# A change to a kernel

A Trainium2 kernel in raw Bass. Each change is traced through the code before it is run; then its result is given, and at the end why.

## The inputs

From the reference program:

~~~python
D_MODEL = 1024
BATCH = 1
SEQ = 512
DEPTH = 1
DA_HEADS = 8
DA_DH = 64
DA_QK = DA_HEADS * 2 * DA_DH
DA_V = DA_HEADS * 2 * DA_DH
DA_QBLOCK = 128
ROPE_THETA = 10000.0
GDN_HEADS = 8
GDN_DK = 128
GDN_DV = 128
GDN_QK = GDN_HEADS * GDN_DK
GDN_VW = GDN_HEADS * GDN_DV
GDN_CONV_DIM = 2 * GDN_QK + GDN_VW
CONV_K = 5
GDN_CHUNK = 64
N_EXPERTS = 16
EXPERT_FF = 2048
CAP_FACTOR = 2
NORM_EPS = 1e-6
IN_WIDTH = 2 * DA_QK + DA_V + GDN_CONV_DIM + GDN_VW + 4 * GDN_HEADS + 2 * D_MODEL
CHUNK = 64
Q_BLOCK = 128
A_HEADS = 4
A_HEAD_DIM = 128
A_WIDTH = A_HEADS * A_HEAD_DIM
A_KV_RANK = 128
IDX_HEADS = 8
IDX_DIM = 64
TOPK_MAX = 256
B_HEADS = 4
B_KEY_DIM = 128
B_VAL_DIM = 128
B_WIDTH = B_HEADS * B_VAL_DIM
B_FORGET = B_HEADS * B_KEY_DIM
D_MIX = A_WIDTH + B_WIDTH
REL_BUCKETS = 32
REL_MAX_DIST = 256
DEEPNORM_ALPHA = (2.0 * DEPTH) ** 0.25
DEEPNORM_BETA = (8.0 * DEPTH) ** -0.25
LN_EPS = 1e-5
RMS_EPS = 1e-6
D_IN_PROJ = int(sum(n for _, n in _SPLITS))
def setup_inputs(seed=0):
    out = dict(first_inputs(seed))
    for name, value in second_inputs(seed + 1).items():
        if name != "x":
            out[name + "_2"] = value
    return out
def setup_inputs(seed=0):
    import zlib
    import numpy as np
    out = dict(_drawn_inputs(seed))
    spreads = {}
    factors = {'gdn_norm_w': 5.323,
     'lambda_q1': 5.717,
     'lambda_k1': 8.0,
     'subln_w': 4.576,
     'norm2_w': 4.173,
     'norm_f_w': 2.734,
     'w_uk_2': 3.175,
     'kv_norm_g_2': 8.0,
     'rel_bias_2': 8.0,
     'lb_logits_2': 4.594,
     'hgrn_norm_g_2': 5.81,
     'ln_b_2': 2.87}
    for name, (base, spread) in spreads.items():
        noise = np.random.default_rng([zlib.crc32(name.encode()), seed]).standard_normal(out[name].shape)
        drawn = base * np.exp(spread * noise) if base else spread * noise
        out[name] = __import__('jax').numpy.asarray(drawn.astype(out[name].dtype))
    for name, factor in factors.items():
        out[name] = (out[name] * factor).astype(out[name].dtype)
    return out
~~~

## The kernel

This version passes the check below. Parts that the changes do not touch are left out, as marked.

~~~python
import math
from contextlib import ExitStack
import numpy as np
import concourse.bass as bass
from concourse import mybir
F32 = mybir.dt.float32
ALU = mybir.AluOpType
ACT = mybir.ActivationFunctionType
AX = mybir.AxisListType.X
P = 128
S = 512
NT = S // P
D = 1024
KD = D // P
HEADS = 8
# ... lines 16 to 18 left out
NE = 16
FF = 2048
CAP = 2 * S // NE
SLAB = 4096
QA, KA, VA, QKVG, ZG, AB = 0, 1024, 2048, 3072, 6144, 7168
GATE_A, GATE_G = 7200, 8224
A_Q, A_CKV, A_IQ, A_IK, A_IW, A_GATE, B_Q, B_F, B_I, B_GATE = 0, 512, 640, 1152, 1216, 1224, 1736, 2248, 2760, 3272
LEVELS = [1, 2, 4, 8, 16, 32, 64]
NL = len(LEVELS)
# ... lines 28 to 31 left out
REL = 640
# ... lines 33 to 40 left out
def shape_table():
# ... lines 42 to 59 left out
    rel = np.arange(REL) - 511
# ... lines 61 to 69 left out
class Chain:
    def __init__(self, eng, own, counts):
        self.eng, self.own, self.counts = eng, own, counts
    def __call__(self, ins, sem=None, last=True):
        sem = self.own if sem is None else sem
        ins.then_inc(sem, 1)
        key = id(sem)
        self.counts[key] = self.counts.get(key, 0) + 1
        if last:
            self.eng.wait_ge(sem, self.counts[key])
def build(nc, io):
    ctx = ExitStack()
    counts = {}
# ... lines 83 to 89 stand in the diff
            for s_ in spent:
                pool.sem_clear(s_)
                counts.pop(id(s_), None)
            cleared.extend(spent)
            spent.clear()
# ... lines 95 to 101 left out
        X = sb("X", NT * D)
        HT = sb("HT", KD * S)
        SL = [sb(f"SL{i}", SLAB) for i in range(4)]
        R12 = sb("R12", 2 * SLAB)
        R = [None, R12[:, 0:SLAB], R12[:, SLAB:2 * SLAB]] + [sb(f"R{i}", SLAB) for i in range(3, 7)]
        wab_ = sb("wab", KD * 32)
# ... lines 108 to 120 left out
        stat = take(32)
# ... lines 122 to 127 left out
        decs = take(64)
        gl = take(64)
# ... lines 130 to 134 left out
        PS = [ctx.enter_context(nc.psum_tensor(f"PS{i}", [P, 512], F32)) for i in range(8)]
        dve_link, act_link, pool_link = sem("dve_link"), sem("act_link"), sem("pool_link")
# ... lines 137 to 144 left out
        def rsqrt(a, out, sums, scale, done, factor=0, eps=0):
# ... lines 146 to 163 left out
        proj_done, proj_evac, raw_turned, rope_done = sem("proj_done"), sem("proj_evac"), sem("raw_turned"), sem("rope_done")
# ... lines 165 to 170 left out
        qT = R[1][:, :].rearrange("p (h s) -> p h s", h=HEADS)
        kT = R[3][:, :].rearrange("p (h s) -> p h s", h=HEADS)
# ... lines 173 to 177 left out
        NQK = 2 * HEADS
# ... lines 179 to 181 left out
        SEVEN = 7
# ... lines 183 to 192 left out
        NST = 5
# ... lines 194 to 197 left out
        st_sum, st_t, st_done, st_act, st_dve = [sem(n) for n in ("st_sum", "st_t", "st_done", "st_act", "st_dve")]
# ... lines 199 to 202 left out
        with nc.Block() as block:
            @block.sync
            def _(sp):
# ... lines 206 to 248 left out
            def _(pool):
# ... lines 250 to 264 left out
            def _(pe):
# ... lines 266 to 335 left out
            def _(act):
# ... lines 337 to 383 left out
            def _(dve):
                v = V()
                def scale(t):
# ... lines 387 to 418 left out
                for i in range(NST):
# ... lines 420 to 424 left out
                    dve.wait_ge(st_done, SEVEN * i + M6 + 1)
# ... lines 426 to 429 left out
                    dve.wait_ge(st_done, SEVEN * i + M7 + 1)
# ... lines 431 to 433 left out
                    dve.wait_ge(st_done, SEVEN * i + M5 + 1)
                    v(tt(to[1, 1], bank_a, seventh, ALU.add), st_dve)
                    dve.wait_ge(st_done, SEVEN * i + M4 + 1)
                    v(tt(to[1, 0], bank_b, one_, ALU.add), st_dve)
                    dve.wait_ge(st_done, SEVEN * i + M3 + 1)
                    v(tt(to[0, 1], bank_a, sixth, ALU.add), st_dve)
# ... lines 440 to 469 stand in the diff
                def scores(n):
# ... lines 471 to 479 stand in the diff
                    pe.wait_ge(pd_ready, n + 1)
                    if n >= 1:
                        pe.wait_ge(pT_ready, n)
                    for c in range(NT):
                        m = pe.transpose(PS[4][:, c * P:(c + 1) * P], p0[n % NB][:, c * P:(c + 1) * P], ident)
                    m.then_inc(pT_done, 1)
                def pv(n):
                    h, t = n // NT, n % NT
                    pe.wait_ge(pT_ready, n + 1)
                    if t == 0 and h >= 2:
                        pe.wait_ge(rstd2, h - 1)
# ... lines 491 to 493 left out
                    m.then_inc(pv_done, 1)
# ... lines 495 to 520 left out
                pe.wait_ge(wab_in, 16)
                pe.wait_ge(pT_ready, NU)
                for t in range(NT):
                    for k in range(KD):
                        m = pe.matmul(PS[4][:, t * 32:(t + 1) * 32], hT[:, k, t * P:(t + 1) * P], wab[:, k, :],
                                      start=(k == 0), stop=(k == KD - 1))
                    if t == 0:
                        sums(HEADS - 1)
                m.then_inc(ab_done, 1)
# ... lines 530 to 536 stand in the diff
                        act.wait_ge(pv_done, n - 1)
                    a(nc.scalar.activation(pT[n % 2].rearrange("p c q -> p (c q)"), PS[4][:, :], ACT.Copy), pT_ready)
                def conv_raw(f):
                    act.wait_ge(cf_done, f + 1)
                    a(nc.scalar.activation(xr[f], PS[5][:, :], ACT.Copy), cf_evac)
                def square(h):
                    act.wait_ge(oT_evac, h + 1)
                    if h >= 2:
                        act.wait_ge(norm_done, h - 1)
                    a(nc.scalar.activation(nrm[h % 2], oaT[:, h, :], ACT.Square), sq_ready)
                def norm(h):
                    act.wait_ge(ss_done, h + 1)
                    rsqrt(a, nrm[h % 2], PS[6 + h % 2][:, :], 1.0 / P, rstd2, LN_SUB)
                for n in range(NU):
                    act.wait_ge(max_ready, n + 1)
                    if n >= NB:
# ... lines 553 to 559 stand in the diff
                        evac(n - 2)
                    if n % 4 == 3:
                        conv_raw(n // 4)
                    if n >= 8 and n % 4 == 0:
                        square(n // 4 - 2)
# ... lines 565 to 572 left out
                act.wait_ge(ab_done, 1)
                a(nc.scalar.activation(stat128, PS[4][:, 0:128], ACT.Copy), ab_evac)
            @block.vector
            def _(dve):
                v = V()
                def maxes(n):
# ... lines 579 to 585 stand in the diff
                    v(nc.vector.tensor_copy(oaT[:, h, :], PS[6 + h % 2][:, :]), oT_evac)
                def norm(h):
                    dve.wait_ge(rstd2, h + 1)
                    o = oaT[:, h, :]
                    v(nc.vector.scalar_tensor_tensor(o, o, sublnc, nrm[h % 2], ALU.mult, ALU.mult), norm_done)
                maxes(0)
                for n in range(NU):
# ... lines 593 to 595 left out
                    dve.wait_ge(exp_done, n + 1)
# ... lines 597 to 613 left out
        sq = [R[6][:, 1536 + i * S:2048 + i * S] for i in range(2)]
        p3_done, conv_done, silu_done, sq3, ss3, rstd3, qk_norm, tr3, tr3_evac = [
            sem(n) for n in ("p3_done", "conv_done", "silu_done", "sq3", "ss3", "rstd3", "qk_norm", "tr3", "tr3_evac")]
# ... lines 617 to 637 left out
        with nc.Block() as block:
            @block.gpsimd
            def _(pool):
                clear_spent(pool)
            @block.sync
            def _(sp):
# ... lines 644 to 647 left out
            def _(pe):
# ... lines 649 to 708 left out
            def _(act):
# ... lines 710 to 747 left out
            def _(dve):
# ... lines 749 to 809 left out
        E4 = {n: sem("d_" + n) for n in names}
# ... lines 811 to 845 left out
        with nc.Block() as block:
            @block.sync
            def _(sp):
# ... lines 849 to 864 left out
            def _(pe):
# ... lines 866 to 889 left out
                def more(n, i):
# ... lines 891 to 904 left out
                    for k in range(KD):
                        m_ = pe.matmul(extra_bank(i)[:, :], piece[m % 2][:, k, :], src[:, k, :], start=(k == 0), stop=(k == KD - 1))
# ... lines 907 to 1042 left out
            def _(act):
# ... lines 1044 to 1092 left out
            def _(pool):
# ... lines 1094 to 1126 left out
            def _(dve):
# ... lines 1128 to 1227 left out
        gate5, merge5, m5, out5 = [sem(n) for n in ("gate5", "merge5", "m5", "out5")]
        q_sum, q_t, q_done, q_act, q_dve = [sem(n) for n in ("q_sum", "q_t", "q_done", "q_act", "q_dve")]
# ... lines 1230 to 1255 left out
        NPAIR = NE // 2
# ... lines 1257 to 1270 left out
        E6 = {n: sem("r_" + n) for n in names}
        names = ("xg", "xc", "selw", "st", "stc", "used", "half", "silu", "h", "tp_done", "tp_evac", "y", "o_done", "o_free")
        E7 = {n: sem("e_" + n) for n in names}
        w_gate, w_up, w_down = io["w_gate"][0], io["w_up"][0], io["w_down"][0]
        RING = [R[1], R[2], R[3], SL[3], SL[2], SL[0], SL[1], R[6]]
        NR = len(RING)
        PER = 12
        DOWN = (0, 2, 1, 3)
        ring_in = [sem(f"ring_in{i}") for i in range(NR)]
# ... lines 1280 to 1282 left out
        PROJ2 = [("b_f", B_F), ("b_q", B_Q), ("a_iq", A_IQ), ("b_i", B_I), ("a_q", A_Q), ("a_gate", A_GATE), ("b_gate", B_GATE)]
        MISC = P + 64 + 8
        wm = R[3][:, 0:KD * MISC].rearrange("p (k n) -> p k n", k=KD)
        nfrow = R[1][:, 0:D]
        consts_in = sem("consts_in")
# ... lines 1288 to 1290 left out
        kvrow = stat128
        def load2(eng, i):
            name, c0 = PROJ2[i]
            load_slab(eng, i % 2, w2[:, c0:c0 + 512], 512)
# ... lines 1295 to 1300 stand in the diff
                w, rows, f0 = (w_gate, w_up)[part // 4], 256, part % 4 * 256
            else:
                w, rows, f0 = w_down, 512, DOWN[part - 8] * 512
            src = w[x, f0:f0 + rows, :].rearrange("(p k) n -> p (k n)", p=P)
            if NR <= r < NR + 4:
                for k in range(2):
                    eng.wait_ge(*((E7["used"], r - NR + 1) if k else (E7["half"], r - NR + 1)))
                    cols = slice(k * 2 * D, (k + 1) * 2 * D)
                    eng.dma_start(RING[r % NR][:, cols], src[:, cols]).then_inc(ring_in[r % NR], 16)
                return
            if r < NE * PER - 1:
                eng.dma_start(RING[r % NR][:, :], src).then_inc(ring_in[r % NR], 16)
                return
            for k in range(4):
                eng.dma_start(RING[r % NR][:, k * D:(k + 1) * D], src[:, k * D:(k + 1) * D]).then_inc(slab_in[4 + k], 16)
# ... lines 1316 to 1320 left out
        with nc.Block() as block:
            @block.sync
            def _(sp):
                halves = lambda src, n: src[:, n * 512:(n + 1) * 512]
                sp.dma_start(wr, io["w_router"][0].rearrange("(k p) e -> p k e", p=P)).then_inc(E6["wr"], 16)
                for slot, src in ((5, halves(w_in[:, GATE_G:GATE_G + D], 1)), (6, halves(wpg, 0)), (4, halves(wpg, 1)),
# ... lines 1327 to 1329 left out
                    elif slot == 0:
                        sp.wait_ge(E4["og_ready"], HEADS)
                    elif slot == 1:
                        sp.wait_ge(q_done, 2 * SEVEN)
                    w5.append((slot, load_slab(sp, slot, src, 512)))
                sp.dma_start(x3, io["x"][0].rearrange("(t p) d -> p t d", p=P)).then_inc(x_in, 16)
                for r in range(NE * PER):
                    if r == 0:
                        sp.wait_ge(q_done, NQ * SEVEN)
                    elif r == 2:
                        sp.dma_start(n2row, io["norm2_w"].to_broadcast([P, D])).then_inc(E6["n2"], 16)
                    elif r == 4:
                        sp.wait_ge(merge5, KD)
                    elif r == 5:
                        sp.wait_ge(m5, 2 * NT)
# ... lines 1345 to 1365 stand in the diff
                sub = nc.gpsimd.tensor_tensor
                for i in range(NQ):
                    slot, (sm, val) = w5[i]
                    w = slab(slot)
                    t1_, t2_ = wsum5[i // 2]
                    pool.wait_ge(sm, val)
                    if i % 2:
                        pool.wait_ge(q_done, SEVEN * (i - 1) + M5 + 1)
                    elif i:
                        pool.wait_ge(E4["og_ready"], HEADS)
                    g(sub(t1_, w[:, KLO, HI], w[:, KLO, LO], ALU.subtract), q_t)
                    g(sub(t2_, w[:, KHI, HI], t1_, ALU.subtract), q_t)
                    g(sub(w[:, KLO, HI], w[:, KHI, HI], w[:, KLO, HI], ALU.subtract), q_t)
# ... lines 1379 to 1384 stand in the diff
                    pe.wait_ge(E4["sq4"], h + 1)
                    if h >= 4:
                        pe.wait_ge(E4["rstd4"], h - 3)
                    pe.matmul(PS[4 + h % 4][:, :], ones, nt[:, h, :], start=True, stop=True).then_inc(E4["ss4"], 1)
                def product(i, p):
# ... lines 1390 to 1393 left out
                    if p == M1:
                        pe.wait_ge(sm, val)
                        if i >= 2:
                            pe.wait_ge(q_dve, dve5(i - 2, "12"))
                            pe.wait_ge(E4["og_ready"], HEADS)
# ... lines 1399 to 1452 left out
                def logits(t):
                    if t == 0:
                        pe.wait_ge(E6["wrn"], 1)
                    pe.wait_ge(E6["low"], t + 1)
                    pe.wait_ge(E6["t_evac"], t + 1)
# ... lines 1458 to 1460 left out
                    m.then_inc(E6["lg_done"], 1)
                for t in range(NT):
                    out_proj(2 * t)
                    if t:
                        turn_x(t - 1)
                    out_proj(2 * t + 1)
                    if t:
# ... lines 1468 to 1473 stand in the diff
                m.then_inc(E6["affT"], 1)
                pe.wait_ge(E6["keep"], 1)
                for t in range(NT):
                    m = pe.transpose(PS[4][:, t * NE:(t + 1) * NE], posT[:, t * P:(t + 1) * P], ident[0:NE, 0:NE])
                m.then_inc(E6["pos"], 1)
                def first_gather(j, k):
                    pe.wait_ge(E6["sel"], 1)
# ... lines 1481 to 1484 left out
                def gather(q, hf):
                    pe.wait_ge(E6["sel"], q + 1)
# ... lines 1487 to 1497 left out
                def wide(banks, x, part):
                    toks = slice(x % 2 * CAP, (x % 2 + 1) * CAP)
                    for j in range(4):
# ... lines 1501 to 1504 left out
                        for k in range(2):
                            first, last = j == 0 and k == 0, j == 3 and k == 1
# ... lines 1507 to 1522 left out
                def down(x, n):
# ... lines 1524 to 1534 left out
                    for k in range(4):
                        hk = HTE[:, c0 + k, half * CAP:(half + 1) * CAP]
                        first, last = n == 0 and k == 0, n == 3 and k == 3
# ... lines 1538 to 1579 left out
            def _(act):
# ... lines 1581 to 1588 left out
                def first(i):
# ... lines 1590 to 1617 left out
                nc.scalar.preload_act_table_set("natural_log_exp_and_others")
                for t in range(NT):
                    act.wait_ge(out5, 2 * t + 2)
                    a(nc.scalar.activation(junk2, x3[:, t, :], ACT.Square, accum_out=stat[:, t:t + 1]))
                    act.wait_ge(E6["t_done"], 2 * t + 2)
# ... lines 1623 to 1628 stand in the diff
                def gathered(q, hf):
                    act.wait_ge(E7["xg"], 2 * q + hf + 7)
                    nc.scalar.activation(XC[q % 2][:, 4 * hf:4 * hf + 4, :], OB[hf][:, :].rearrange("p (k n) -> p k n", k=4),
                                         ACT.Copy).then_inc(E7["xc"], 1)
                for c in range(KD):
                    act.wait_ge(E7["xg"], c + 1)
                    nc.scalar.activation(XC[0][:, c, :], first_bank(c), ACT.Copy).then_inc(E7["xc"], 1)
                for x in range(NE):
                    for j in range(2):
                        act.wait_ge(E7["used"], PER * x + 4)
# ... lines 1639 to 1647 left out
            def _(dve):
# ... lines 1649 to 1729 left out
                dve.wait_ge(E6["n2"], 16)
                dve.wait_ge(E6["wr"], 16)
                v(tt(wr, wr, bc(norm2c, NE), ALU.mult), E6["wrn"])
                for t in range(NT):
                    for n in range(2):
                        u = 2 * t + n
                        xs = x3[:, t, n * 512:(n + 1) * 512]
                        dve.wait_ge(m5, u + 1)
                        v(tt(xs, xs, PS[u % 4][:, :], ALU.add), out5)
                    dve.wait_ge(E6["t_done"], 2 * t + 1)
                    v(nc.vector.tensor_copy(hT[:, 0:4, t * P:(t + 1) * P], PS[4][:, :].rearrange("p (k n) -> p k n", k=4)), E6["low"])
# ... lines 1741 to 1746 stand in the diff
                v(tt(lg3, lg3, bc(stat[:, 0:4], NE), ALU.subtract), E6["lgm"])
                dve.wait_ge(E6["exp"], 1)
                v(nc.vector.reduce_sum(stat[:, 4:8], lg3, AX))
                v(nc.vector.reciprocal(stat[:, 4:8], stat[:, 4:8]))
                v(tt(aff3, lg3, bc(stat[:, 4:8], NE), ALU.mult), E6["aff"])
                dve.wait_ge(E6["affT"], 1)
# ... lines 1753 to 1759 left out
                dve.wait_ge(E6["pos"], 1)
# ... lines 1761 to 1769 left out
                for q in range(NPAIR):
# ... lines 1771 to 1773 left out
                    for e in range(2):
# ... lines 1775 to 1781 left out
                        dve.wait_ge(E7["used"], PER * x + 12)
# ... lines 1783 to 1785 left out
                        if e == 0:
                            dve.wait_ge(E7["st"], q + 1)
                            nc.vector.tensor_copy(STc, OB[0][:, :].rearrange("p (t n) -> p t n", t=NT)).then_inc(E7["stc"], 1)
                    if q == NPAIR - 1:
                        break
                    for n in range(2 * NT):
                        t, half = n // 2, n % 2
# ... lines 1793 to 1863 stand in the diff
                    load2(sp, i)
                    if i == 2:
                        for h in range(4):
                            sp.wait_ge(E10["fr"], h + 1)
                            sp.dma_start(scratch[h].rearrange("(p u) -> p u", p=P), frow[:, h, :]).then_inc(E10["out"], 16)
                        sp.wait_ge(E10["out"], 64)
                        for h in range(4):
                            skew = scratch[h, P - 1:P - 1 + P * (REL - 1)].rearrange("(p u) -> p u", p=P)[:, 0:512]
                            sp.dma_start(bias_m[:, h, :], skew).then_inc(E10["in"], 16)
                sp.wait_ge(E12["t"], 4)
                sp.dma_start(w_uv, io["w_uv_2"][0].rearrange("h r v -> r h v")).then_inc(E9["wuv"], 16)
                for n in range(2):
                    sp.wait_ge(E9["p"], UNIT[("a_gate", "b_gate")[n], 3] + 1)
                    sp.dma_start(wo_half[n], wo2[:, n * 512:(n + 1) * 512].rearrange("(k p) n -> p k n", p=P)).then_inc(wo_in[n], 16)
                sp.wait_ge(E10["in"], 64)
# ... lines 1879 to 1884 stand in the diff
                g(nc.gpsimd.memset(c16(resets)[:, :, 0:1], 0.0), E12["reset"])
                for i in range(1, NL + 1):
                    s_ = LEVELS[i - 1]
                    lower = blocks(FB[i % 2], s_)[:, :, 0:s_]
                    pool.wait_ge(E12["F"], i)
                    g(nc.gpsimd.tensor_tensor(lower, lower, blocks(kk, s_)[:, :, 0:s_], ALU.mult), E12["K"])
                pool.wait_ge(E12["e"], 2)
                g(nc.gpsimd.tensor_tensor(kk, kk, FB[1], ALU.mult), E12["kd"])
                pool.wait_ge(E12["Q"], NL)
                g(nc.gpsimd.tensor_tensor(bq, bq, FB[0], ALU.mult), E12["qe"])
                clear_spent(pool)
            @block.tensor
            def _(pe):
# ... lines 1898 to 1903 left out
                def turn_tile(t):
                    pe.wait_ge(E8["x"], t + 1)
                    if t == 3:
                        pe.wait_ge(E8["t_evac"], 1)
                    for k in range(KD):
                        m = pe.transpose(pair(t + 1)[k // 4][:, k % 4 * P:(k % 4 + 1) * P], x3[:, t, k * P:(k + 1) * P], ident)
                        if k % 4 == 3:
                            m.then_inc(E8["t_done"], 1)
                def latent(t):
                    if t == 0:
                        pe.wait_ge(consts_in, 128)
                    pe.wait_ge(E8["t_evac"], t + 1)
                    if t == 3:
                        pe.wait_ge(E8["high"], 1)
                    for k in range(KD):
# ... lines 1919 to 1924 stand in the diff
                turn_tile(1)
                latent(0)
                turn_tile(2)
                latent(1)
# ... lines 1929 to 1931 left out
                def turn_ik():
                    pe.wait_ge(E8["free"], 2)
                    for t in range(NT):
                        m = pe.transpose(PS[2][0:64, t * P:(t + 1) * P], iktok[:, t, :], ident)
                    m.then_inc(E9["ikt"], 1)
# ... lines 1937 to 2029 left out
                for n, (i, name, j) in enumerate(UNITS):
# ... lines 2031 to 2057 left out
                    if n == SUMS:
                        for h in range(4):
                            sums(h)
                    for m in dots_after(n):
                        index_dot(m)
            @block.scalar
            def _(act):
                a = A()
                def tile(t):
                    act.wait_ge(E8["add"], 2 * t + 2)
                    a(nc.scalar.activation(junk, x3[:, t, :], ACT.Square, accum_out=stat[:, t:t + 1]))
                    rsqrt(a, stat[:, 8 + t:9 + t], stat[:, t:t + 1], 1.0 / D, E8["rstd"])
                def take_tile(t):
                    for hf in range(2 if t < 3 else 1):
                        act.wait_ge(E8["t_done"], 2 * t + hf + 1)
                        a(nc.scalar.activation(hT[:, 4 * hf:4 * hf + 4, t * P:(t + 1) * P],
# ... lines 2074 to 2177 left out
            def _(dve):
                v = V()
                tt, ts, stt = nc.vector.tensor_tensor, nc.vector.tensor_scalar, nc.vector.scalar_tensor_tensor
                def add_pair(t):
                    for half in range(2):
                        xs = x3[:, t, half * 512:(half + 1) * 512]
                        dve.wait_ge(E8["o_done"], 2 * t + half + 1)
                        v(tt(xs, xs, pair(t)[half][:, :], ALU.add), E8["add"])
# ... lines 2186 to 2191 stand in the diff
                scale(0)
                add_pair(2)
                scale(1)
                add_pair(3)
                scale(2)
                scale(3)
                dve.wait_ge(E8["t_done"], 8)
                v(nc.vector.tensor_copy(hT[:, 4:8, 3 * P:4 * P], pair(4)[1][:, :].rearrange("p (k s) -> p k s", k=4)), E8["high"])
# ... lines 2200 to 2202 left out
                dve.wait_ge(E9["lbe"], 1)
# ... lines 2204 to 2217 left out
                def diff(i):
                    s_ = LEVELS[i - 1]
                    b_, f_ = blocks(bb, s_), blocks(FB[i % 2], s_)
# ... lines 2221 to 2223 left out
                def add(i):
# ... lines 2225 to 2230 left out
                    s_ = LEVELS[i - 1]
# ... lines 2232 to 2250 left out
                def weigh(n):
                    t, h = ITEMS[n]
                    W = (t + 1) * P
                    sc = score[t - 1][:, 0:W]
# ... lines 2255 to 2260 left out
                def choose(t, r0=0, r1=TOPK // 8):
                    W = (t + 1) * P
                    sc = score[t - 1][:, 0:W]
# ... lines 2264 to 2270 left out
                def queries(i):
                    s_ = LEVELS[i - 1]
# ... lines 2273 to 2288 left out
                last = c16(bb)[:, :, P - 1:P].to_broadcast([P, 16, P])
# ... lines 2290 to 2301 left out
                    v(nc.vector.tensor_copy(OGl[:, :, c * P:(c + 1) * P], PS[2 + c % 2][:, :].rearrange("p (h t) -> p h t", h=4)), E12["oe"])
# ... lines 2303 to 2307 left out
                        sem_ = E12["S"] if h == 3 else None
# ... lines 2309 to 2343 left out
        with nc.Block() as block:
            @block.sync
            def _(sp):
# ... lines 2347 to 2355 left out
            def _(pe):
# ... lines 2357 to 2428 left out
            def _(act):
                a = A()
                nc.scalar.preload_act_table_set("natural_log_exp_and_others")
                def evac(n):
# ... lines 2433 to 2476 left out
            def _(dve):
# ... lines 2478 to 2540 left out
def kernel(**inputs):
# ... lines 2542 to 2546 left out
    io = {name: nc.dram_tensor(name, a.shape, mybir.dt.from_np(a.dtype), kind="ExternalInput").ap()
          for name, a in arrays.items()}
    io["scratch"] = nc.dram_tensor("scratch", [4, P * REL], F32, kind="Internal").ap()
    io["out"] = nc.dram_tensor("y", [1, S, D], F32, kind="ExternalOutput").ap()
# ... lines 2551 to 2553 left out
~~~

## The check

Each version is built for the chip and then run in the instruction-level simulator with its race detector on. The run must end, and the outputs must be finite and agree with the reference within bounds. A version can fail by a data race, a semaphore race, a deadlock, NaN or inf, wrong values, a read of memory that it has not written, or a refusal by the build. The simulator fills memory that was never written with NaN and refuses most reads of bytes that still belong to an earlier tile.

## Change 1, to the kernel above

~~~diff
--- before.py
+++ after.py
@@ -83,7 +83,7 @@
     with ctx:
         def sb(name, cols):
             return ctx.enter_context(nc.sbuf_tensor(name, [P, cols], F32))
-        spent, cleared = [], []
+        spent, cleared, clean = [], [], []
         def sem(name):
             return cleared.pop(0) if cleared else ctx.enter_context(nc.semaphore(name))
         def clear_spent(pool):
@@ -440,30 +440,31 @@
                 dve.wait_ge(lam_exp, 1)
                 v(nc.vector.tensor_tensor(lam[:, 0:1], lam[:, 2:3], lam[:, 3:4], ALU.subtract))
                 v(nc.vector.tensor_scalar(lam[:, 0:1], lam[:, 0:1], LAMBDA_INIT, None, ALU.add))
-        oaT = R[5][:, :].rearrange("p (h s) -> p h s", h=HEADS)
-        r6 = R[6]
-        NB = 3
-        p0 = [r6[:, i * 512:(i + 1) * 512] for i in range(NB)]
-        p1 = [r6[:, (NB + i) * 512:(NB + i + 1) * 512] for i in range(NB)]
-        pT = [r6[:, 3072:3584].rearrange("p (c q) -> p c q", c=NT), r6[:, 3584:4096].rearrange("p (c q) -> p c q", c=NT)]
-        score_done, max_ready, exp_done, pd_ready, pT_done, pT_ready, pv_done, oT_evac = (
-            sem("score_done"), sem("max_ready"), sem("exp_done"), sem("pd_ready"), sem("pT_done"),
-            sem("pT_ready"), sem("pv_done"), sem("oT_evac"))
-        rstd2 = sem("rstd2")
-        sq_ready, ss_done, norm_done = sem("sq_ready"), sem("ss_done"), sem("norm_done")
-        NU = HEADS * NT
-        NEAR = 8
-        xr = [X[:, i * S:(i + 1) * S] for i in range(NEAR)]
-        nrm = [R[2][:, i * 512:(i + 1) * 512] for i in range(2)]
-        cf_done, cf_evac, wab_in, ab_done, ab_evac = [sem(n) for n in ("cf_done", "cf_evac", "wab_in", "ab_done", "ab_evac")]
-        wab = wab_[:, :].rearrange("p (k n) -> p k n", k=KD)
-        with nc.Block() as block:
+            oaT = R[5][:, :].rearrange("p (h s) -> p h s", h=HEADS)
+            r6 = R[6]
+            NB = 3
+            p0 = [r6[:, i * 512:(i + 1) * 512] for i in range(NB)]
+            p1 = [r6[:, (NB + i) * 512:(NB + i + 1) * 512] for i in range(NB)]
+            pT = [r6[:, 3072:3584].rearrange("p (c q) -> p c q", c=NT), r6[:, 3584:4096].rearrange("p (c q) -> p c q", c=NT)]
+            score_done, max_ready, exp_done, pd_ready, pT_done, pT_ready, pv_done, oT_evac = (
+                sem("score_done"), sem("max_ready"), sem("exp_done"), sem("pd_ready"), sem("pT_done"),
+                sem("pT_ready"), sem("pv_done"), sem("oT_evac"))
+            rstd2 = sem("rstd2")
+            sq_ready, ss_done, norm_done = sem("sq_ready"), sem("ss_done"), sem("norm_done")
+            NU = HEADS * NT
+            NEAR = 8
+            xr = [X[:, i * S:(i + 1) * S] for i in range(NEAR)]
+            nrm = [R[2][:, i * 512:(i + 1) * 512] for i in range(2)]
+            cf_done, cf_evac, wab_in, ab_done, ab_evac = [sem(n) for n in ("cf_done", "cf_evac", "wab_in", "ab_done", "ab_evac")]
+            wab = wab_[:, :].rearrange("p (k n) -> p k n", k=KD)
             @block.sync
             def _(sp):
                 sp.dma_start(wab, w_in[:, AB:AB + 32].rearrange("(k p) n -> p k n", p=P)).then_inc(wab_in, 16)
                 for g in range(8, 12):
                     if g >= 10:
                         sp.wait_ge(cf_done, 4 * (g - 9))
+                    else:
+                        sp.wait_ge(st_done, SEVEN * (g - 4))
                     load_slab(sp, g % 4, w_in[:, g * 512:(g + 1) * 512], 512)
             @block.tensor
             def _(pe):
@@ -471,9 +472,14 @@
                     h, t = n // NT, n % NT
                     if n >= 2:
                         pe.wait_ge(exp_done, n - 1)
+                    elif n:
+                        pe.wait_ge(st_dve, 5 * NST)
+                    else:
+                        pe.wait_ge(rope_done, NQK)
+                        pe.wait_ge(st_dve, 5 * (NST - 1))
                     for m_ in range(2):
                         rows_ = slice(64 * m_, 64 * m_ + 64)
-                        m = pe.matmul(PS[2 * (n % 2) + m_][:, :], qT[rows_, h, t * P:(t + 1) * P], kT[rows_, h, :],
+                        m = pe.matmul(PS[2 * ((n + 1) % 2) + m_][:, :], qT[rows_, h, t * P:(t + 1) * P], kT[rows_, h, :],
                                       start=True, stop=True)
                     m.then_inc(score_done, 1)
                 def turn(n):
@@ -530,7 +536,6 @@
             @block.scalar
             def _(act):
                 a = A()
-                nc.scalar.preload_act_table_set("natural_log_exp_and_others")
                 def evac(n):
                     act.wait_ge(pT_done, n + 1)
                     if n >= 2:
@@ -553,7 +558,7 @@
                         act.wait_ge(pT_done, n - NB + 1)
                     s = stat[:, 8 * (n % NB):8 * (n % NB) + 8]
                     for m_, p in ((0, p0), (1, p1)):
-                        ins = nc.scalar.activation(p[n % NB], PS[2 * (n % 2) + m_][:, :], ACT.Exp, scale=0.125,
+                        ins = nc.scalar.activation(p[n % NB], PS[2 * ((n + 1) % 2) + m_][:, :], ACT.Exp, scale=0.125,
                                                    bias=s[:, 2 + m_:3 + m_], accum_out=s[:, 4 + m_:5 + m_])
                         a(ins, exp_done if m_ else None)
                     if n >= 2:
@@ -579,7 +584,7 @@
                     s = stat[:, 8 * (n % NB):8 * (n % NB) + 8]
                     dve.wait_ge(score_done, n + 1)
                     for m_ in range(2):
-                        v(nc.vector.reduce_max(s[:, m_:m_ + 1], PS[2 * (n % 2) + m_][:, :], AX))
+                        v(nc.vector.reduce_max(s[:, m_:m_ + 1], PS[2 * ((n + 1) % 2) + m_][:, :], AX))
                     v(nc.vector.tensor_scalar(s[:, 2:4], s[:, 0:2], -0.125, None, ALU.mult), max_ready)
                 def out(h):
                     dve.wait_ge(pv_done, NT * h + NT)
@@ -1295,6 +1300,8 @@
             after2[i] = slab_n[i % 2]
         after2 = {}
         quarter_in = []
+        def free_ring(eng, buf):
+            eng.wait_ge(E7["used"], max(r for r in range(NE * PER) if RING[r % NR] is buf) + 1)
         def expert_slab(eng, r):
             x, part = r // PER, r % PER
             if part < 8:
@@ -1345,21 +1352,15 @@
                     elif r >= NR + 4:
                         sp.wait_ge(E7["used"], r - NR + 1)
                     expert_slab(sp, r)
-                def free_ring(buf):
-                    sp.wait_ge(E7["used"], max(r for r in range(NE * PER) if RING[r % NR] is buf) + 1)
-                free_ring(R[1])
+                free_ring(sp, R[1])
                 sp.dma_start(nfrow, io["norm_f_w"].unsqueeze(0).to_broadcast([P, D])).then_inc(consts_in, 16)
                 sp.dma_start(onehot, io["table"][0:32, T_BUCKET:T_BUCKET + REL]).then_inc(consts_in, 16)
                 sp.dma_start(rb, io["rel_bias_2"]).then_inc(consts_in, 16)
                 sp.dma_start(kvrow, io["kv_norm_g_2"].to_broadcast([P, P])).then_inc(consts_in, 16)
                 sp.dma_start(w_uk, io["w_uk_2"][0].rearrange("h d r -> d h r")).then_inc(consts_in, 16)
-                free_ring(R[3])
+                free_ring(sp, R[3])
                 for to, c, n in ((0, A_CKV, P), (P, A_IK, 64), (P + 64, A_IW, 8)):
                     sp.dma_start(wm[:, :, to:to + n], w2[:, c:c + n].rearrange("(k p) n -> p k n", p=P)).then_inc(consts_in, 16)
-                for i in range(2):
-                    last = max(r for r in range(NE * PER) if RING[r % NR] is SL[i])
-                    sp.wait_ge(E7["used"], last + 1)
-                    load2(sp, i)
             @block.gpsimd
             def _(pool):
                 g = G_()
@@ -1379,6 +1380,8 @@
                     pool.wait_ge(q_done, SEVEN * i + M1 + 1)
                     g(sub(w[:, KLO, LO], w[:, KHI, LO], t2_, ALU.subtract), q_t)
                 clear_spent(pool)
+                g(nc.gpsimd.memset(gl[:, 63:64], 0.0))
+                clean.append((pool_link, counts[id(pool_link)]))
             @block.tensor
             def _(pe):
                 def sums(h):
@@ -1468,6 +1471,7 @@
                         logits(t - 1)
                 turn_x(NT - 1)
                 logits(NT - 1)
+                pe.wait_ge(*clean[0])
                 pe.wait_ge(E6["aff"], 1)
                 for t in range(NT):
                     m = pe.transpose(PS[7][0:NE, t * P:(t + 1) * P], aff3[:, t, :], ident)
@@ -1623,6 +1627,7 @@
                     a(nc.scalar.activation(hT[:, 4:8, t * P:(t + 1) * P], PS[5][:, :].rearrange("p (k n) -> p k n", k=4), ACT.Copy),
                       E6["t_evac"])
                     rsqrt(a, stat[:, 8 + t:9 + t], stat[:, t:t + 1], 1.0 / D, E6["rstd"])
+                act.wait_ge(*clean[0])
                 act.wait_ge(E6["lgm"], 1)
                 a(nc.scalar.activation(lg, lg, ACT.Exp), E6["exp"])
                 nc.scalar.preload_act_table(ACT.Silu)
@@ -1741,6 +1746,7 @@
                     dve.wait_ge(E6["rstd"], t + 1)
                     v(nc.vector.scalar_tensor_tensor(h2[:, t, :], x3[:, t, :], stat[:, 8 + t:9 + t], n2row, ALU.mult, ALU.mult))
                 lps = PS[6][:, 0:64].rearrange("p (t e) -> p t e", t=NT)
+                dve.wait_ge(*clean[0])
                 dve.wait_ge(E6["lg_done"], NT)
                 v(tt(lg3, lps, bc(stat[:, 8:12], NE), ALU.mult))
                 v(nc.vector.reduce_max(stat[:, 0:4], lg3, AX))
@@ -1793,71 +1799,74 @@
                         xs = x3[:, t, half * 512:(half + 1) * 512]
                         dve.wait_ge(E7["o_done"], 8 * q + n + 1)
                         tt(xs, xs, OB[half][:, :], ALU.add).then_inc(E7["o_free"], 1)
-        E8 = {n: sem("f_" + n) for n in ("o_done", "add", "rstd", "x", "t_done", "t_evac", "high", "misc", "free")}
-        def r4(ap):
-            return ap.rearrange("p (h s) -> p h s", h=4)
-        c16 = lambda ap: ap.rearrange("p (a t) -> p a t", a=16)
-        aqT, qlT = r4(R[1][:, 0:2048]), r4(R[1][:, 2048:4096])
-        iqT, ikz = r4(R[2][:, 0:2048]), (R[2][:, 2048:2560], R[2][:, 2560:3072])
-        cT, ctok = R[2][:, 3072:3584], R[2][:, 3584:4096].rearrange("p (t r) -> p t r", t=NT)
-        agT, bgT = r4(SL[2][:, 0:2048]), r4(SL[2][:, 2048:4096])
-        bq, kk, bb = R[4][:, 0:2048], R[4][:, 2048:4096], R[5][:, 0:2048]
-        bqT, kkT, OGl, vtok = r4(bq), r4(kk), r4(bb), r4(R[5][:, 2048:4096])
-        iw = gl[:, 0:32]
-        lb, olb, lbt = stat[:, 12:16], stat[:, 16:20], stat[:, 20:32]
-        sig = [R[6][:, i * 512:(i + 1) * 512] for i in range(2)]
-        csq = R[6][:, 1024:1536]
-        iktok = R[6][:, 1024:1280].rearrange("p (t n) -> p t n", t=NT)
-        names = ("p", "evac", "ikpad", "lbd", "lbe", "lb", "c_rstd", "c", "ct", "ct_evac", "ql", "ql_evac", "f", "ln", "wuv", "ikt", "ik")
-        E9 = {n: sem("g_" + n) for n in names}
-        UNITS = []
-        for i, (name, _) in enumerate(PROJ2):
-            UNITS += [(i, name, j) for j in range(4)]
-        UNIT = {(name, j): n for n, (_, name, j) in enumerate(UNITS)}
-        w_uv = kk[:, 0:512].rearrange("p (h r) -> p h r", h=4)
-        keep, bias_m = r4(R[3][:, 0:2048]), r4(R[3][:, 2048:4096])
-        frow = R[1][:, 0:4 * REL].rearrange("p (h u) -> p h u", h=4)
-        score = [R[6][:, 1536 + i * 512:2048 + i * 512] for i in range(3)]
-        rel2 = [R[6][:, 3072 + i * 512:3584 + i * 512] for i in range(2)]
-        rel4 = rel2 + [R[6][:, 1024:1536], R[6][:, 512:1024]]
-        def rel(n):
-            return rel2[n % 2] if n < 8 else rel4[n % 4]
-        mx = gl[:, 32:40]
-        scratch = io["scratch"]
-        E10 = {n: sem("i_" + n) for n in ("dot", "relu", "used", "f", "fr", "out", "in")}
-        ITEMS = [(t, h) for t in range(1, NT) for h in range(8)]
-        FB = [SL[2][:, 0:2048], SL[2][:, 2048:4096]]
-        sco = c16(SL[3][:, 0:2048])
-        QF = [SL[3][:, 2048 + i * 1024:3072 + i * 1024] for i in range(2)]
-        KDt = SL[3][:, 2048:4096].rearrange("p (a d) -> p a d", a=16)
-        Sb = R[6][:, 0:512].rearrange("p (h d) -> p h d", h=4)
-        tmp = R[6][:, 512:1024]
-        resets = FB[0]
-        eL = decs[:, 0:16]
-        sq12 = [SL[2][:, 2048 + i * 512:2560 + i * 512] for i in range(4)]
-        E12 = {n: sem("k_" + n) for n in ("diff", "reset", "F", "Q", "K", "s", "sc", "e", "qe", "kd", "t", "te", "o", "oe", "u", "S", "sq", "ss", "rs", "n", "el")}
-        blocks = lambda ap, s_: ap.rearrange("p (n w) -> p n w", w=2 * s_)
-        L_END = [4 + i for i in range(NL)] + [NL + 5]
-        wo2 = io["w_o_2"][0]
-        wo_half = [SL[1 - n][:, :].rearrange("p (k n) -> p k n", k=KD) for n in range(2)]
-        wo_in = [sem(f"wo_in{n}") for n in range(2)]
-        BIAS0, LEVEL0, TURN, SCAN0, C_TURN, SUMS = 1, 8, 17, 18, 21, 22
-        SUM_BANK = (PS[2], PS[3], PS[6], PS[7])
-        QLAT0 = UNIT["a_gate", 1]
-        def pair(t):
-            return PS[2 * (t % 3):2 * (t % 3) + 2]
-        def misc(b):
-            return PS[6 + b][:, 0:2 * MISC].rearrange("p (t n) -> p t n", t=2)
-        junk = R[5][:, 0:D]
-        DOTS = {12: 3, 13: 3, 14: 2, 16: 4, 17: 4, 18: 2, 19: 2, 20: 2, 21: 2}
-        def dots_after(n):
-            first = sum(c for u, c in DOTS.items() if u < n)
-            return range(first, first + DOTS.get(n, 0))
-        spent.extend([gate5, merge5, m5, out5, q_sum, q_t, q_done, q_act, q_dve, *E6.values(), *E7.values(), *ring_in,
-                      *[E4[n] for n in ("qq4", "sq4", "ss4", "rstd4", "og_ready")]])
-        with nc.Block() as block:
+            E8 = {n: sem("f_" + n) for n in ("o_done", "add", "rstd", "x", "t_done", "t_evac", "high", "misc", "free")}
+            def r4(ap):
+                return ap.rearrange("p (h s) -> p h s", h=4)
+            c16 = lambda ap: ap.rearrange("p (a t) -> p a t", a=16)
+            aqT, qlT = r4(R[1][:, 0:2048]), r4(R[1][:, 2048:4096])
+            iqT, ikz = r4(R[2][:, 0:2048]), (R[2][:, 2048:2560], R[2][:, 2560:3072])
+            cT, ctok = R[2][:, 3072:3584], R[2][:, 3584:4096].rearrange("p (t r) -> p t r", t=NT)
+            agT, bgT = r4(SL[2][:, 0:2048]), r4(SL[2][:, 2048:4096])
+            bq, kk, bb = R[4][:, 0:2048], R[4][:, 2048:4096], R[5][:, 0:2048]
+            bqT, kkT, OGl, vtok = r4(bq), r4(kk), r4(bb), r4(R[5][:, 2048:4096])
+            iw = gl[:, 0:32]
+            lb, olb, lbt = stat[:, 12:16], stat[:, 16:20], stat[:, 20:32]
+            sig = [R[6][:, i * 512:(i + 1) * 512] for i in range(2)]
+            csq = R[6][:, 1024:1536]
+            iktok = R[6][:, 1024:1280].rearrange("p (t n) -> p t n", t=NT)
+            names = ("p", "evac", "ikpad", "lbd", "lbe", "lb", "c_rstd", "c", "ct", "ct_evac", "ql", "ql_evac", "f", "ln", "wuv", "ikt", "ik")
+            E9 = {n: sem("g_" + n) for n in names}
+            UNITS = []
+            for i, (name, _) in enumerate(PROJ2):
+                UNITS += [(i, name, j) for j in range(4)]
+            UNIT = {(name, j): n for n, (_, name, j) in enumerate(UNITS)}
+            w_uv = kk[:, 0:512].rearrange("p (h r) -> p h r", h=4)
+            keep, bias_m = r4(R[3][:, 0:2048]), r4(R[3][:, 2048:4096])
+            frow = R[1][:, 0:4 * REL].rearrange("p (h u) -> p h u", h=4)
+            score = [R[6][:, 1536 + i * 512:2048 + i * 512] for i in range(3)]
+            rel2 = [R[6][:, 3072 + i * 512:3584 + i * 512] for i in range(2)]
+            rel4 = rel2 + [R[6][:, 1024:1536], R[6][:, 512:1024]]
+            def rel(n):
+                return rel2[n % 2] if n < 8 else rel4[n % 4]
+            mx = gl[:, 32:40]
+            scratch = io["scratch"]
+            E10 = {n: sem("i_" + n) for n in ("dot", "relu", "used", "f", "fr", "out", "in")}
+            ITEMS = [(t, h) for t in range(1, NT) for h in range(8)]
+            FB = [SL[2][:, 0:2048], SL[2][:, 2048:4096]]
+            sco = c16(SL[3][:, 0:2048])
+            QF = [SL[3][:, 2048 + i * 1024:3072 + i * 1024] for i in range(2)]
+            KDt = SL[3][:, 2048:4096].rearrange("p (a d) -> p a d", a=16)
+            Sb = R[6][:, 0:512].rearrange("p (h d) -> p h d", h=4)
+            tmp = R[6][:, 512:1024]
+            resets = FB[0]
+            eL = decs[:, 0:16]
+            sq12 = [SL[2][:, 2048 + i * 512:2560 + i * 512] for i in range(4)]
+            E12 = {n: sem("k_" + n) for n in ("diff", "reset", "F", "Q", "K", "s", "sc", "e", "qe", "kd", "t", "te", "o", "oe", "u", "S", "sq", "ss", "rs", "n", "el")}
+            blocks = lambda ap, s_: ap.rearrange("p (n w) -> p n w", w=2 * s_)
+            L_END = [4 + i for i in range(NL)] + [NL + 5]
+            wo2 = io["w_o_2"][0]
+            wo_half = [SL[1 - n][:, :].rearrange("p (k n) -> p k n", k=KD) for n in range(2)]
+            wo_in = [sem(f"wo_in{n}") for n in range(2)]
+            BIAS0, LEVEL0, TURN, SCAN0, C_TURN, SUMS = 1, 8, 17, 18, 21, 22
+            SUM_BANK = (PS[2], PS[3], PS[6], PS[7])
+            QLAT0 = UNIT["a_gate", 1]
+            def pair(t):
+                return PS[2 * (t % 3):2 * (t % 3) + 2]
+            def misc(b):
+                return PS[6 + b][:, 0:2 * MISC].rearrange("p (t n) -> p t n", t=2)
+            junk = R[5][:, 0:D]
+            DOTS = {12: 3, 13: 3, 14: 2, 16: 4, 17: 4, 18: 2, 19: 2, 20: 2, 21: 2}
+            def dots_after(n):
+                first = sum(c for u, c in DOTS.items() if u < n)
+                return range(first, first + DOTS.get(n, 0))
+            spent.extend([gate5, merge5, m5, out5, q_sum, q_t, q_done, q_act, q_dve, *E6.values(), *E7.values(), *ring_in,
+                          *[E4[n] for n in ("qq4", "sq4", "ss4", "rstd4", "og_ready")]])
             @block.sync
             def _(sp):
+                sp.wait_ge(*clean[0])
+                for i in range(2):
+                    free_ring(sp, SL[i])
+                    load2(sp, i)
                 for i in range(2, len(PROJ2)):
                     used = UNIT[PROJ2[i - 2][0], 3] + 1
                     sp.wait_ge(E9["p"], used)
@@ -1879,6 +1888,7 @@
             @block.gpsimd
             def _(pool):
                 g = G_()
+                pool.wait_ge(E7["used"], NE * PER)
                 g(nc.gpsimd.memset(ikz[0][64:128, :], 0.0), E9["ikpad"])
                 g(nc.gpsimd.memset(ikz[1][0:64, :], 0.0), E9["ikpad"])
                 g(nc.gpsimd.memset(resets, 1.0))
@@ -1919,6 +1929,9 @@
                         m = pe.matmul(misc(t // 2)[:, t % 2, :], hT[:, k, t * P:(t + 1) * P], wm[:, k, :],
                                       start=(k == 0), stop=(k == KD - 1))
                     m.then_inc(E8["misc"], 1)
+                pe.wait_ge(E7["stc"], NPAIR)
+                pe.wait_ge(E7["tp_evac"], 2 * NE)
+                pe.wait_ge(E7["y"], NE)
                 for t in range(NT):
                     last_pair(t)
                 turn_tile(0)
@@ -2186,6 +2199,7 @@
                 def scale(t):
                     dve.wait_ge(E8["rstd"], t + 1)
                     v(stt(x3[:, t, :], x3[:, t, :], stat[:, 8 + t:9 + t], nfrow, ALU.mult, ALU.mult), E8["x"])
+                dve.wait_ge(E7["o_free"], 2 * NT * (NPAIR - 1))
                 add_pair(0)
                 add_pair(1)
                 dve.wait_ge(consts_in, 128)
~~~

### Trace

1. The diff, in order.
 - `clean` list added beside `spent, cleared`.
 - The attention stage loses its own `with nc.Block()`. Its buffers (R[5], R[6], X, R[2]) and semaphores are now made inside the preceding block.
 - Attention sync gains a wait on `st_done` for g = 8, 9 (SL[0], SL[1]).
 - `scores(n)` gains waits for n = 0 and 1. Its banks, and those of the Exp and the `reduce_max`, go from `2 * (n % 2)` to `2 * ((n + 1) % 2)`.
 - One table preload is removed.
 - `free_ring` becomes a shared helper, and the two `load2` calls move later.
 - The expert stage's pool gains a memset of `gl[:, 63:64]` and records its `pool_link` count. PE, ACT, DVE and later SP wait on it.
 - The stage of E8 to E12 joins the expert block, with waits on E7 added on pool, PE and DVE.

2. Bank swap. Unit 0: PE writes PS[2], PS[3]; `maxes(0)` reads `PS[2 * (1 % 2) + m_]`, the same pair; Exp reads the same pair. Unit 1 has PS[0], PS[1]; unit 2 has PS[2], PS[3] after `exp_done >= 1`; unit 31 has PS[0], PS[1] after `exp_done >= 30`, which unit 29 made on that pair. All three users changed together, so the rotation holds.

3. Can score 0 overtake the preceding stage? It reads qT and kT, and `rope_done >= NQK` (16, two per head) covers both. On PSUM, `st_dve >= 5 * (NST - 1)` = 20 covers products 0 to 3, so product 4 may still be draining while PE writes PS[2], PS[3]. The definitions of `bank_a` and `bank_b` are left out; the printed lines do not place product 4 in PS[2] or PS[3]. The bank swap and the 20 fit each other if product 4 sits elsewhere. Score 1 takes PS[0], PS[1] only after 25, when every DVE addition is done. No printed line shows a conflict here, but this is an open point.

4. Other new writes of attention. Exp 0 writes R[6] after `max_ready >= 1`. That comes from `maxes(0)`, which stands after all `st` and `lam` work on DVE's queue; the score it reads followed every `st` matmul on PE, and rope is covered by 16. `turn(0)` writes PS[4] after `pd_ready >= 1`, which again lies behind DVE's earlier work and ACT's own. `pv` needs `pT_ready`, later still. X and R[2] are written by ACT at n = 3 and n = 8. The conv matmuls' placement (PS[5]) is left out.

5. Slabs. Is SL[0] free when g = 8 loads? The wait is 7·4 = 28, so four products are complete; for g = 9 it is 35, all five. With five products and slab g - 4 as the earlier tenant (4 and 5), the numbers match products 3 and 4 holding slabs 4 and 5. The pool's in-place sums feed those products, so they come before. For g = 10, 11 the waits 4 and 8 on `cf_done` are unchanged. The slab of each product is not printed, though 28 and 35 agree with it.

6. The removed preload. The merged block's ACT already runs an Exp (`lam_exp`). The Trainium skill's page on ScalarE's activation LUTs says that the compiler back end puts a load before each activation needing one, so a missing preload costs time, not values.

7. Recycled semaphores. `sem("f_o_done")` and its fellows may pop semaphores that pool clears inside this very block. Order: pool runs `clear_spent`, then the memset raises `pool_link` on completion, which cannot start before the clears ahead of it on that queue. PE waits `clean[0]` before the `aff` transposes, ACT before the Exp, DVE before `lg_done`, SP at the head of its second part; pool is itself in order. Every E8 to E12 wait or increment stands after those places. `pool_link` only grows, so later counts still satisfy the wait. `consts_in` and slab semaphores are not among the new ones.
 Can it cycle? Pool needs its weight slabs, `og_ready` and `q_done` up to product M1 of the last i; the slabs and `og_ready` come before SP's and DVE's own waits on `clean[0]`, and PE issues those products before `turn_x`, `logits` and the wait. No cycle.

8. Memset of `gl[:, 63:64]`. Who else uses column 63? Later, `iw` takes 0:32 and `mx` 32:40. If `lg` shares `gl` (definition left out), DVE's first write, ACT's Exp and PE's `aff` read all stand after the `clean` wait. A constant fill on SBUF is legal for GpSimd.

9. Second clear, at the end of pool's second part, now hits E6, E7, `ring_in` and others in the block that uses them. Might a waiter be late? Pool first waits `E12["Q"] >= NL`. That needs the b_f and b_q projections, hence SL[0] and SL[1], loaded by SP after its last E7 waits (190 and 191). PE, ACT and DVE did their E7 waits before their E8 work, on which Q rests. Loose increments: `o_free` last reaches 2·4·7 = 56, and DVE waits 56; `used` 192 is waited by pool; `stc`, `tp_evac`, `y` by PE. Every clear is ordered.

10. Data at the second seam. Pool memsets ikz (R[2]) and `resets` (SL[2]), both ring slots; `E7["used"] >= 192` means PE has read the last slab, and DVE's own wait `PER * x + 12` at x = 15 shows 192 is reached. PE's `last_pair` writes PS[0] to PS[5]: `stc >= 8` is raised by a copy behind q = 6's additions on DVE's strict FIFO, so OB reads are over; `tp_evac >= 32` and `y >= 16` end the other evacuations. Those totals are raised on unprinted lines, though their form fits two transposes and one output per expert. The wide banks were drained before the transposes that need h.

11. DVE's `add_pair(0)` rereads x3, which unguarded `tt(...).then_inc(o_free)` wrote; the wait for 56 closes that. ACT's `junk` in R[5] follows `E8["add"] >= 2`, as in the same stage before. wm and nfrow are guarded by `consts_in >= 128`: eight DMAs of 16.

12. `load2` now runs after `free_ring(sp, SL[i])`: SL[0] is r % 8 = 5, last r = 189, wait 190; SL[1], 190, wait 191. `after2` is filled before PE's second part is traced. The helper compares the same objects as RING holds.

13. Weighing. No printed line yields a fault. The riskiest new access is score 0's write of PS[2], PS[3] during product 4; `pe.wait_ge(st_dve, 5 * (NST - 1))` with the swapped pair closes it as far as can be read, and a bank conflict there would be the first failure. The forecast is a pass.

Verdict before the run: it passes the check (chance of passing: 77 in 100).

### Result

The version passed the check. It also gave the right result on a Trainium2 chip.

## Why change 1 passed

A near version failed with a semaphore race:

~~~text
SemaphoreRace: DVE (I-14332) waits for semaphore $160 p3_done >= 1 but is not ordered after Pool (I-9204) (cleared it to 0), which can make it false again: on hardware the wait may pass before that, after it, or never.
~~~

From that version to this one (the hunks that bear on the fault; 8 others are left out):

~~~diff
--- before.py
+++ after.py
@@ -1749,4 +1747,5 @@
                     v(nc.vector.scalar_tensor_tensor(h2[:, t, :], x3[:, t, :], stat[:, 8 + t:9 + t], n2row, ALU.mult, ALU.mult))
                 lps = PS[6][:, 0:64].rearrange("p (t e) -> p t e", t=NT)
+                dve.wait_ge(*clean[0])
                 dve.wait_ge(E6["lg_done"], NT)
                 v(tt(lg3, lps, bc(stat[:, 8:12], NE), ALU.mult))
@@ -2200,7 +2200,7 @@
                     dve.wait_ge(E8["rstd"], t + 1)
                     v(stt(x3[:, t, :], x3[:, t, :], stat[:, 8 + t:9 + t], nfrow, ALU.mult, ALU.mult), E8["x"])
+                dve.wait_ge(E7["o_free"], 2 * NT * (NPAIR - 1))
                 add_pair(0)
                 add_pair(1)
-                dve.wait_ge(*clean[0])
                 dve.wait_ge(consts_in, 128)
                 scale(0)
~~~

The easiest place to break was semaphore reuse at the joined expert block. `sem` does `cleared.pop(0)`, so the E8 to E12 names can be semaphores that pool's `clear_spent` clears in that same block. With no block boundary left, only `clean[0]` orders the other engines after the clear. Pool raises it with `g(nc.gpsimd.memset(gl[:, 63:64], 0.0))` behind the clears, and DVE now waits `dve.wait_ge(*clean[0])` before `E6["lg_done"]`, ahead of every E8 wait.

The near version had that DVE wait only after `add_pair(0)` and `add_pair(1)`. The first wait in `add_pair(0)` is `E8["o_done"]` with 2·0 + 0 + 1 = 1. The message reports DVE waiting for `$160 p3_done >= 1`, not ordered after Pool's clear (I-9204). That is likely `E8["o_done"]` on a recycled semaphore; the message gives the old name, not the new one. A count left over from `p3_done` could let the wait pass before PE's output exists. In the version that passed, PE's own wait on `clean[0]` stands before `last_pair`; where it stood in the near version is not printed. A PE wait placed just before `last_pair` would not hold DVE back, since the leftover count could let DVE through.

The rule comes from the message: a wait must be ordered after any clear that can make it false again, unless the clear is itself ordered after the wait, as in step 9. The recycling comes from the code.

The trace in hindsight. Step 7 decided it: it saw that E8 names may reuse semaphores cleared in the block, and placed DVE's `clean[0]` wait before all of them. Step 13 nevertheless ranked score 0's write of PS[2], PS[3] as riskiest; the near version failed at step 7's place instead.

Recounted: 56 for `o_free`, waits 190 and 191 for SL[0] and SL[1], 192 for `used`, eight DMAs giving 128, score thresholds 20 and 25.

Steps 3 and 5 rested on left-out bank and slab assignments, step 4 on the conv banks, step 8 on `lg`, step 10 on unprinted totals. The pass settles these doubts for the checker: no conflict was reported. The correct result on the chip is one observation and proves no ordering there.

To carry over. When two blocks are merged and semaphores are recycled after a clear inside the merged block, check for each engine that its first wait on, and its first increment of, any recycled semaphore is ordered after the clear, most simply by its own earlier wait on the clear's signal; another engine's wait alone does not cover it.
